# A change to a kernel

A Trainium2 kernel in Tile. Each change is traced through the code before it is run; then its result is given, and at the end why.

## The inputs

From the reference program:

~~~python
D_MODEL = 1024
BATCH = 1
SEQ = 256
DEPTH = 2
CHUNK = 64
Q_BLOCK = 128
HEAD_DIM = 64
N_HEADS_SB = 8
N_HEADS_DIFF = 4
N_HEADS_CHUNK = D_MODEL // HEAD_DIM
D_SB = N_HEADS_SB * HEAD_DIM
D_DIFF = N_HEADS_DIFF * 2 * HEAD_DIM
D_MIX = D_SB + D_DIFF
D_IN_EVEN = 3 * D_SB + 3 * D_DIFF
ROPE_THETA = 500000.0
ROT_DIM = HEAD_DIM // 4
LEFT_CHUNKS = 8
BAND = (LEFT_CHUNKS + 1) * CHUNK
REL_CLIP = 128
N_REL = 2 * REL_CLIP + 1
D_FF_DENSE = 2816
N_EXPERTS = 8
TOP_K = 2
D_FF_EXPERT = 3584
RMS_EPS = 1e-6
N_EVEN = (DEPTH + 1) // 2
N_ODD = DEPTH // 2
kernel_name = 'hybrid_stickbreak_diff_chunkband_moe_trunk'
F32 = jnp.float32
~~~

The reference program's inputs, by name, type and shape:

~~~text
x: float32 [1, 256, 1024]
positions: int32 [1, 256]
ev_attn_norm: float32 [1, 1024]
ev_w_in: float32 [1, 1024, 3072]
ev_q_norm: float32 [1, 64]
ev_k_norm: float32 [1, 64]
ev_lambda_q1: float32 [1, 64]
ev_lambda_k1: float32 [1, 64]
ev_lambda_q2: float32 [1, 64]
ev_lambda_k2: float32 [1, 64]
ev_subln: float32 [1, 128]
ev_w_out: float32 [1, 1024, 1024]
ev_ffn_norm: float32 [1, 1024]
ev_w_gate: float32 [1, 1024, 2816]
ev_w_up: float32 [1, 1024, 2816]
ev_w_down: float32 [1, 2816, 1024]
od_attn_norm: float32 [1, 1024]
od_w_qkv: float32 [1, 1024, 3072]
od_q_norm: float32 [1, 64]
od_k_norm: float32 [1, 64]
od_rel_bias: float32 [1, 16, 257]
od_w_out: float32 [1, 1024, 1024]
od_ffn_norm: float32 [1, 1024]
od_router: float32 [1, 1024, 8]
od_we_gate: float32 [1, 8, 1024, 3584]
od_we_up: float32 [1, 8, 1024, 3584]
od_we_down: float32 [1, 8, 3584, 1024]
~~~

## The kernel

This version passes the check below. Parts that the changes do not touch are left out, as marked.

~~~python
import math
from collections import deque
from contextlib import ExitStack, contextmanager
import concourse.bass as bass
import concourse.tile as tile
from concourse import mybir
from concourse._compat import with_exitstack
F32 = mybir.dt.float32
F32R = mybir.dt.float32r
BF = mybir.dt.bfloat16
I32 = mybir.dt.int32
U32 = mybir.dt.uint32
AF = mybir.ActivationFunctionType
OP = mybir.AluOpType
AX = mybir.AxisListType
EngineType = mybir.EngineType
P = 128
D = 1024
S = 256
T = S // P
KB = D // P
HD = 64
N_DF = 4
FFD = 2816
NE = 8
# ... lines 26 to 33 left out
C_GA0, C_GF0, C_GA1, C_GF1, C_HG, C_DG, C_FREQ, C_RG, C_LAM, C_SUB, C_END = 0, 8, 16, 24, 32, 34, 36, 44, 76, 332, 460
RAW_A, RAW_B, SPLIT = 7, 6, 5
MAIN, OV = 64, 32
GROUPS = P // OV
CAP = MAIN + OV
@with_exitstack
def kernel_body(ctx: ExitStack, tc: tile.TileContext, A: dict, out: bass.AP):
    nc = tc.nc
    consts = ctx.enter_context(tc.tile_pool(name="consts", bufs=1))
    raws = ctx.enter_context(tc.tile_pool(name="raws", bufs=RAW_A))
    wsp = ctx.enter_context(tc.tile_pool(name="wsp", bufs=SPLIT))
    sm = ctx.enter_context(tc.tile_pool(name="sm", bufs=2))
    wide = ctx.enter_context(tc.tile_pool(name="wide", bufs=1))
    psm = ctx.enter_context(tc.tile_pool(name="psm", bufs=2, space=bass.MemoryType.PSUM))
    def mm(o, lhsT, rhs, start, stop):
        nc.tensor.matmul(o, lhsT, rhs, start=start, stop=stop, skip_group_check=True)
# ... lines 50 to 57 left out
    ring = deque([(raws, "raw")] * RAW_A)
    once = set()
# ... lines 60 to 67 left out
    def load_cols(segs, pieces=1):
        raw = []
# ... lines 70 to 80 left out
    def load_rows(w, r0, nr, pieces=1):
        raw = []
# ... lines 83 to 91 left out
        raw = []
# ... lines 93 to 100 left out
    class Blocks:
        def __init__(self, raw):
            self.raw = raw
            self.parts = {}
# ... lines 105 to 121 left out
    class Feed:
        def __init__(self, loads):
            self.loads, self.raw, self.parts, self.at = iter(loads), [], [], 0
        def fill(self, n):
            while len(self.parts) <= n:
                if not self.raw:
                    load, step = next(self.loads, (None, 0))
# ... lines 129 to 136 left out
        def take(self, ahead=SPLIT - 1):
            self.fill(self.at + ahead)
            self.at += 1
            return self.parts[self.at - 1]
    COMPUTE = (EngineType.PE, EngineType.Activation, EngineType.DVE)
    @contextmanager
    def in_order():
        bb = nc.cur_bb
        before = bb.bb.instructions[-1] if bb.bb.instructions else None
# ... lines 146 to 149 left out
        last = {}
        for i in traced[start:]:
            branch = "Conditional" in type(i).__name__
            for engine in COMPUTE if branch else (i.engine,):
                if engine not in COMPUTE:
                    continue
                if engine in last:
                    tc.add_manual_dep(i, last[engine], mybir.DependencyInfo(
# ... lines 158 to 166 left out
    cst = consts.tile([P, C_LAM], F32, name="cst")
# ... lines 168 to 171 left out
    first = [raw_tile() for _ in range(2)]
# ... lines 173 to 186 left out
    ident = consts.tile([P, P], F32, name="ident")
    nc.gpsimd.memset(ident, 1.0)
    nc.gpsimd.affine_select(ident, ident, pattern=[[1, P]], compare_op=OP.is_equal, fill=0.0,
                            base=0, channel_multiplier=-1)
    def rstd_of(ss, n, w, scale=1.0, name="ry"):
# ... lines 192 to 196 left out
        nc.scalar.activation(y, u, AF.Exp, scale=-0.5)
# ... lines 198 to 205 left out
    class Norm:
        def __init__(self, gcol):
            self.hT = [wide.tile([P, KB, S], F32R, name="hT" + s) for s in "hl"]
            self.ss = sm.tile([P, T, 2], F32, name="xss")
            self.gcol = gcol
        def turn(self, kbs):
            for k in kbs[::2]:
                pt = bank("tr").rearrange("p (b s) -> p b s", b=2)
# ... lines 214 to 219 left out
                for b in range(2):
                    last = nc.vector.scalar_tensor_tensor(self.hT[1][:, k + b], pt[:, b], g[b],
                                                          self.hT[0][:, k + b].bitcast(F32), op0=OP.mult, op1=OP.subtract)
            return last.ins
        def squares(self, h, pool, tag, bufs=1):
# ... lines 225 to 227 left out
        def rstd(self):
            ss = sm.tile([P, T], F32, name="xs")
            nc.vector.tensor_tensor(ss, self.ss[:, :, 0], self.ss[:, :, 1], op=OP.add)
            self.rx = rstd_of(ss, D, T, name="rx")
        def __getitem__(self, i):
            t, kb = i
            return self.hT[0][:, kb, t * P:(t + 1) * P], self.hT[1][:, kb, t * P:(t + 1) * P]
    def trans_split(src, nkb, parts):
        for kb in range(0, nkb, 2):
            pt = bank("tr").rearrange("p (b s) -> p b s", b=2)
# ... lines 238 to 241 left out
    def trans_keep(src, dst, scale):
        for b in range(0, 4, 2):
            pt = bank("tr").rearrange("p (b s) -> p b s", b=2)
# ... lines 245 to 249 left out
    def products(norm, wb, plan=None, tag="mm"):
        o = [bank(tag) for _ in range(T)]
        for step in plan or [(t, range(KB)) for t in range(T)]:
            if callable(step):
                step()
            else:
                t, kbs = step
# ... lines 257 to 275 left out
        norm = norm()
# ... lines 277 to 283 left out
    def oT_tiles():
        return [wide.tile([P, KB, S], F32R, name="oT" + s) for s in "hl"]
# ... lines 286 to 288 left out
    with ExitStack() as ph:
        act = ph.enter_context(tc.tile_pool(name="act0", bufs=1, reuse_waits="tile"))
        norm = Norm(C_GA0)
# ... lines 292 to 308 left out
        def head_squares(o):
            ss = sm.tile([P, T, 8], F32, name="hss")
# ... lines 311 to 335 left out
        def diff_scores(hh):
# ... lines 337 to 349 left out
            for m in range(2):
# ... lines 351 to 354 left out
                for t, (a, w) in enumerate(SEG):
                    nc.scalar.activation(e[:, m, a:a + w], zs[m][:, a:a + w], AF.Exp, bias=mx[:, m, t:t + 1],
                                         scale=rm[:, t:t + 1], accum_out=sums[:, m, t:t + 1])
# ... lines 358 to 363 left out
            pt = bank("tr")
# ... lines 365 to 416 left out
        with in_order():
# ... lines 418 to 427 left out
            one = [range(b, b + 1) for b in range(2)]
# ... lines 429 to 440 left out
        nc.gpsimd.affine_select(smask, smask, pattern=[[1, P]], compare_op=OP.is_gt, fill=NEG, base=0,
                                channel_multiplier=-1)
        part = act.tile([P, 2, P], F32, name="part")
        nc.gpsimd.memset(part, -1.0)
        nc.gpsimd.affine_select(part[:, 0], part[:, 0], pattern=[[-1, P]], compare_op=OP.is_ge, fill=0.0, base=0,
                                channel_multiplier=1)
        both = act.tile([P, 2, P], F32R, name="both")
        nc.gpsimd.tensor_copy(both, part)
        suf, negones = both[:, 0], both[:, 1]
        identb = act.tile([P, P], BF, name="identb")
        nc.gpsimd.tensor_copy(identb, ident)
        late = act.tile([P, C_END - C_LAM], F32, name="late")
        nc.sync.dma_start(late, A["small"][:, C_LAM:])
        with tc.issue_after(turned[0]):
# ... lines 455 to 457 left out
            for t in range(T):
                nc.vector.tensor_scalar(ang[:, t, :], cst[:, C_FREQ:C_FREQ + 8], posf[:, t:t + 1], None, op0=OP.mult)
# ... lines 460 to 462 left out
            for nm, sh in (("cos", 0.25), ("sin", 0.0)):
# ... lines 464 to 466 left out
                nc.vector.tensor_scalar(kf, ang, 1.0 / (2.0 * math.pi), sh, op0=OP.mult, op1=OP.add)
                nc.vector.tensor_copy(ki, kf)
                nc.vector.tensor_copy(kf, ki)
                nc.vector.scalar_tensor_tensor(r, kf, -C1, ang, op0=OP.mult, op1=OP.add)
                nc.vector.scalar_tensor_tensor(r, kf, -C2, r, op0=OP.mult, op1=OP.add)
                if sh:
# ... lines 473 to 478 left out
        for m in range(2):
            for i, (nm, half) in enumerate((("cos", 0), ("sin", 1), ("cos", 1), ("sin", 0))):
                g = C_RG + m * ROT + half * 8
                nc.vector.tensor_tensor(rot[:, m, i], cs[nm], cst[:, None, g:g + 8].to_broadcast([P, T, 8]), op=OP.mult)
        dg = act.tile([P, 2], F32, name="dg")
        nc.vector.tensor_scalar(dg[:, 0:1], cst[:, C_DG:C_DG + 1], SCALE, None, op0=OP.mult)
        nc.vector.tensor_copy(dg[:, 1:2], cst[:, C_DG + 1:C_DG + 2])
# ... lines 486 to 519 left out
        acc = [[bank("mm") for _ in range(T)], [bank("za") for _ in range(T)]]
# ... lines 521 to 525 left out
        norm = last_rows(acc, four(oT, 0), Blocks(load_rows(w_out, 0, 4)), 4, lambda: Norm(C_GF0), (act, "sq"))
    with ExitStack() as ph:
        act = ph.enter_context(tc.tile_pool(name="act1", bufs=1, reuse_waits="tile"))
        wg, wu, wd = A["ev_w_gate"][0], A["ev_w_up"][0], A["ev_w_down"][0]
        acc = [[bank("za" if h else "zb") for t in range(T)] for h in range(2)]
        chunks = [(0, 256)] + [(c, 512) for c in range(256, FFD, 512)]
        def gate_up(c0, n, plan=None):
            a = act.tile([P, T, 512], F32, name="a", bufs=2)
# ... lines 534 to 542 left out
            for t in range(T):
                nc.scalar.activation(a[:, t, :n], g[t][:, :n], AF.Silu, scale=norm.rx[:, t:t + 1])
# ... lines 545 to 547 left out
            for t in range(T):
                nc.vector.scalar_tensor_tensor(a[:, t, :n], us[t], norm.rx[:, t:t + 1], a[:, t, :n],
                                               op0=OP.mult, op1=OP.mult)
            aT = [act.tile([P, 4, S], F32R, name="aT" + s, bufs=2) for s in "hl"]
# ... lines 552 to 554 left out
        for c0, n in chunks:
# ... lines 556 to 563 left out
        norm = last_rows(acc, pend[2], Blocks(load_rows(wd, pend[0], 4)), 4, lambda: Norm(C_GA1), (act, "a", 2))
    w_qkv, w_out = A["od_w_qkv"][0], A["od_w_out"][0]
    oT = oT_tiles()
    with ExitStack() as ph:
        act = ph.enter_context(tc.tile_pool(name="act2", bufs=1, reuse_waits="tile"))
        hg = act.tile([P, 2], F32, name="hg")
        nc.vector.tensor_scalar(hg[:, 0:1], cst[:, C_HG:C_HG + 1], SCALE, None, op0=OP.mult)
        nc.vector.tensor_copy(hg[:, 1:2], cst[:, C_HG + 1:C_HG + 2])
        rel = A["rel"]
        wr = act.tile([P, KB, NE], F32, name="wr")
        nc.scalar.dma_start(wr, A["router"])
        split_from(wr16[:, :, 0:NE], wr16[:, :, NE:], wr)
        def band_scores(pr, qT, kT, rq):
            hp = pr % 4
            rb = act.tile([P, 2, S], F32, name="rb", bufs=2)
            nc.gpsimd.dma_start(rb, bass.AP(tensor=rel.tensor, offset=rel.offset + 2 * pr * REL_W + 1,
                                            ap=[[1, P], [REL_W, 2], [1, S]]))
            nc.gpsimd.memset(rb[0:64, :, 0:64], NEG)
            zs = [ztile() for _ in range(2)]
            for j in range(2):
                ps = slice(j * HD, j * HD + HD)
                mm(zs[j][:, 0:P], qT[ps, hp, 0:P], kT[ps, hp, 0:P], True, False)
            for j in range(2):
                ps = slice(j * HD, j * HD + HD)
                mm(zs[j][:, P:384], qT[ps, hp, P:S], kT[ps, hp, :], False, True)
            e = act.tile([P, 2, 384], F32, name="e", bufs=2)
            mx = sm.tile([P, 2, T], F32, name="mx", bufs=4)
            sums = sm.tile([P, 2, T], F32, name="sums", bufs=4)
            eTs = []
            for j in range(2):
                for t, (a, w) in enumerate(SEG):
                    nc.vector.scalar_tensor_tensor(e[:, j, a:a + w], zs[j][:, a:a + w], rq[:, t, 2 * hp + j:2 * hp + j + 1],
                                                   rb[:, j, w - 1::-1], op0=OP.mult, op1=OP.add)
                    nc.vector.tensor_reduce(mx[:, j, t:t + 1], e[:, j, a:a + w], axis=AX.X, op=OP.max, negate=True)
                for t, (a, w) in enumerate(SEG):
# ... lines 599 to 601 left out
                for t, (a, w) in enumerate(SEG):
                    nc.vector.tensor_scalar(e[:, j, a:a + w], e[:, j, a:a + w], sums[:, j, t:t + 1], None, op0=OP.mult)
                pt = bank("tr")
                for b in range(3):
                    nc.tensor.transpose(pt[:, b * P:(b + 1) * P], e[:, j, b * P:(b + 1) * P], ident)
                eT = act.tile([P, 384], F32, name="eT", bufs=8)
                nc.scalar.activation(eT, pt[:, :384], AF.Copy)
                eTs.append(eT)
            return eTs
        def band_out(pr, eTs, v):
            hp = pr % 4
            ov = bank("tr")
            cs = [slice((2 * hp + j) * HD, (2 * hp + j + 1) * HD) for j in range(2)]
            for j in range(2):
                mm(ov[j * HD:(j + 1) * HD, 0:S], v[:, 0, cs[j]], eTs[j][:, 0:S], True, False)
            for j in range(2):
                mm(ov[j * HD:(j + 1) * HD, P:S], v[:, 1, cs[j]], eTs[j][:, S:384], False, True)
            split_from(oT[0][:, pr], oT[1][:, pr], ov[:, :S])
        QT, KT, RQ, V, E = {}, {}, {}, {}, {}
        def qk(half, plan=None):
            n8 = act.tile([P, 2, T, 512], F32, name="qkn", tag="n8")
            QT[half] = act.tile([P, 4, S], F32, name="qT")
            KT[half] = act.tile([P, 4, S], F32, name="kT")
# ... lines 625 to 631 left out
            o = products(norm, Blocks(load_cols([(w_qkv, D + half * 512, 512)])))
# ... lines 633 to 635 left out
            nc.vector.tensor_tensor(k4, k4, r.rearrange("p (t h) -> p t h", t=T)[:, :, :, None]
                                    .to_broadcast([P, T, 8, HD]), op=OP.mult)
# ... lines 638 to 640 left out
        def vv(half):
            V[half] = act.tile([P, T, 512], F32, name="v")
            keep(products(norm, Blocks(load_cols([(w_qkv, 2 * D + half * 512, 512)]))), V[half])
# ... lines 644 to 659 left out
        acc = [[bank("mm") for _ in range(T)], [bank("za") for _ in range(T)]]
# ... lines 661 to 667 left out
    eg, eu, ed = A["od_we_gate"][0], A["od_we_up"][0], A["od_we_down"][0]
    class Chunk:
        def __init__(self, e, c0, n, i):
            self.e, self.c0, self.n, self.i = e, c0, n, i
            self.last = c0 + n == FFE
    def order():
        found = []
        for e in range(0, NE, 2):
            at, num = [0, 0], [0, 0]
            for j, n in (((0, 512), (0, 1024), (1, 1536), (0, 2048), (1, 2048)) if e == 0 else ((0, 1536), (1, 2048), (0, 2048), (1, 1024), (1, 512)) if e == NE - 2 else ((0, 1536), (1, 1536), (0, 2048), (1, 2048))):
                found.append(Chunk(e + j, at[j], n, num[j]))
                at[j] += n
                num[j] += 1
# ... lines 681 to 686 stand in the diff
        nk = max(1, 2048 // n)
        def load():
            r = piece()[:, 0:nk * n].rearrange("p (k c) -> p k c", c=n)
            nc.sync.dma_start(r, w[k * P:(k + nk) * P, c0:c0 + n].rearrange("(kb p) c -> p kb c", p=P))
            return r
        return load
    def rows_piece(w, r0):
        def load():
            r = piece().rearrange("p (j c) -> p j c", j=2)
# ... lines 696 to 708 stand in the diff
        yield from downs(chunks[-1])
    class Pieces:
        def __init__(self, loads, skip=0):
            self.loads, self.tiles = iter(loads), deque()
            for _ in range(skip):
                next(self.loads)
        def more(self, n):
            for _ in range(n):
                load = next(self.loads, None)
                if load:
                    self.tiles.append(load())
        def take(self, n):
            return [self.tiles.popleft() for _ in range(n)]
    with ExitStack() as ph:
        act = ph.enter_context(tc.tile_pool(name="act3", bufs=1, reuse_waits="tile"))
        rawb = ph.enter_context(tc.tile_pool(name="rawb", bufs=RAW_B, reuse_waits="tile"))
        iota8 = act.tile([P, 8], F32, name="iota8")
# ... lines 726 to 732 stand in the diff
                                channel_multiplier=-1)
        nc.gpsimd.memset(ones, 1.0)
        quarter = act.tile([P, 2], F32, name="quarter")
# ... lines 736 to 741 stand in the diff
        pos = act.tile([P, T, NE], F32, name="pos")
# ... lines 743 to 768 stand in the diff
            h = n // 2
            return [(b, min(512, h - b)) for b in range(0, h, 512)]
        def over_width(n):
# ... lines 772 to 785 stand in the diff
                    to, cols = o[k * OV:(k + 1) * OV, 0:w], r[:, k * w:(k + 1) * w]
# ... lines 787 to 793 stand in the diff
                n = min(512, w - b)
                for i in range(n // P):
                    c, j = b + i // 2 * 256, i % 2
                    nc.tensor.transpose(pt[:, i * P:(i + 1) * P], a[:, c + j:c + 2 * P - 1 + j:2], ident)
                nc.scalar.activation(dst[:, b:b + n], pt[:, 0:n], AF.Copy)
        def turn_128(a, w, dst):
            for b in range(0, w, 2 * P):
                pt = banks(1)[0]
                n = min(2 * P, w - b) // P * 2
                for i in range(n):
                    c = b + i // 2 * P + i % 2
                    for h in range(2):
                        mm(pt[h * 64:(h + 1) * 64, i * P:(i + 1) * P], a[:, c:c + P - i % 2:2], ident, True, True)
                for h in range(2):
                    ps = slice(h * 64, (h + 1) * 64)
                    nc.scalar.activation(dst[ps, b:b + n * 64].rearrange("p (i g s) -> p i g s", i=n, g=2),
                                         pt[ps, 0:n * P].rearrange("p (i g q s) -> p i g q s", i=n, g=2, q=2)[:, :, :, h],
                                         AF.Copy)
        def blocks(i0, tiles, w, m):
            found = []
            for i, r in enumerate(tiles, i0):
                for j in range(2):
                    found.append((2 * i + j, r[:, j], (i % (w // 256) * 2 + j) * P + i // (w // 256) * m))
            return found
        def main_down(y, aT, i0, tiles, n, start, stop):
            for f, r, at in blocks(i0, tiles, n // 2, MAIN):
                for k in range(2):
                    mm(y[k * MAIN:(k + 1) * MAIN], aT[:, at:at + MAIN], r[:, k * 512:(k + 1) * 512],
                       start and f == 0, stop and f == n // P - 1)
        def over_down(y, aT, i0, tiles, n, start, stop):
            for f, r, at in blocks(i0, tiles, 256 if by_128(n) else over_width(n), OV):
                if by_128(n):
                    at = ((f // 4 * 2 + f % 2) * 2 + f // 2 % 2) * OV
                for k in range(GROUPS):
                    mm(y[k * OV:(k + 1) * OV, 0:256], aT[:, at:at + OV], r[:, k * 256:(k + 1) * 256],
                       start and f == 0, stop and f == n // P - 1)
        def sums():
            yx = act.tile([P, T, D], F32, name="yx")
            for t in range(T):
                nc.scalar.activation(yx[:, t], x[:, t], AF.Copy)
            room = wide.tile([P, 2, 1024], F32R, name="oTl")
            return (yx, room[:, 0].rearrange("p (i c) -> p i c", i=2),
                    room[:, 1, 0:2 * T * P].rearrange("p (e t s) -> p e t s", e=2, t=T),
# ... lines 837 to 852 stand in the diff
            def turn_over(self):
                pt = banks(1)[0][:, 0:T * P].rearrange("p (t s) -> p t s", t=T)
                with arm(self.rv):
                    self.turned(pt, OV, slice(MAIN, CAP))
                    for r in range(2):
                        nc.scalar.activation(total[3][:, r], pt, AF.Copy, scale=quarter[:, r:r + 1])
            def add_to(self, t, h, o):
                s = slice(h * 512, h * 512 + 512)
                yx = total[0][:, t, s]
                nc.vector.scalar_tensor_tensor(yx, o, comb[:, t, self.e:self.e + 1], yx, op0=OP.mult, op1=OP.add)
            def split(self):
                split_from(total[1][:, 0], total[1][:, 1], self.y)
            def split_over(self, yy):
                split_from(yy[:, 0], yy[:, 1], self.yo[:, 0:256])
            def main_sums(self, os, t, stop):
                for i in range(2):
                    for k in range(2):
                        ps = slice(k * MAIN, (k + 1) * MAIN)
                        mm(os[k], self.dT[ps, t], total[1][ps, i], i == 0, stop and i == 1)
            def over_sums(self, os, yy, start):
                for t in range(T):
                    for r in range(2):
                        for i in range(2):
                            for h in range(2):
                                ps = slice(h * P // 2, (h + 1) * P // 2)
                                mm(os[t][h][:, r * 256:(r + 1) * 256], total[3][ps, r, t], yy[ps, i], start and i == 0,
                                   i == 1)
            def add(self, t):
                os = banks(2)
# ... lines 882 to 884 left out
            def add_over(self, yy):
                self.split_over(yy)
                os = [banks(2) for _ in range(T)]
# ... lines 888 to 891 left out
            def finish(self, over):
                yy = split_room()
                self.split()
                with arm(self.rv):
                    over()
                    self.split_over(yy)
                os = [banks(2) for _ in range(T)]
                for t in range(T):
                    self.main_sums(os[t], t, self.rv is not None)
                with arm(self.rv):
                    self.over_sums(os, yy, False)
                for t in range(T):
                    for k in range(2):
                        self.add_to(t, k, os[t][k])
                        s = slice(k * 512, k * 512 + 512)
                        nc.sync.dma_start(out[t * P:(t + 1) * P, s], total[0][:, t, s])
        def split_room():
            pool, tag = ring[0]
            ring.rotate(-1)
            return pool.tile([P, 2, 2, 512], F32R, name=tag)[:, 0, :, 0:256]
        @contextmanager
        def arm(rv):
            if rv is None:
                yield
                return
            with tc.If(rv > MAIN):
                with in_order():
# ... lines 919 to 926 stand in the diff
            return found
        def activate(a, os, n, us=None):
            for o, (c, w) in zip(os, parts(n)):
                if us:
# ... lines 931 to 939 stand in the diff
                turn(turned.pop()[:, 0:n], n, aTs[0][i % 2])
            def turn_over(i):
                n = chunks[i].n
                (turn_128 if by_128(n) else turn)(ao, over_width(n), aTs[1][i % 2])
            def down(i, turns=None):
                q = chunks[i]
                x, cuts = found[q.e], spans(q.n // 256)
                for p, (i0, m) in enumerate(cuts):
                    dn = feed.take(m)
                    final = q.last and p == len(cuts) - 1
                    main_down(x.y, aTs[0][i % 2], i0, dn, q.n, q.i == 0, q.last)
                    def over():
                        over_down(x.yo, aTs[1][i % 2], i0, dn, q.n, q.i == 0, q.last)
                    if turns and not p:
                        turn_main(turns)
                    if final and i == len(chunks) - 1:
                        x.finish(over)
# ... lines 957 to 959 left out
                        yy = act.tile([P, 2, 512], F32R, name="a")[:, :, 0:256]
                    same = turns and not p and chunks[turns].e == q.e
                    with arm(x.rv):
                        over()
                        if same:
                            turn_over(turns)
                        if final:
                            x.add_over(yy)
                    if turns and not p and not same:
                        with arm(found[chunks[turns].e].rv):
                            turn_over(turns)
# ... lines 971 to 982 stand in the diff
                            mid[2]()
# ... lines 984 to 990 stand in the diff
            for i, q in enumerate(chunks):
                x, n = found[q.e], q.n
                done = first and not i
                before = ready.pop() if ready else None
                m = len(parts(n))
                ow = over_width(n)
                part = ao[:, 0:ow]
                def gate():
                    turned.insert(0, act.tile([P, 1024], F32, name="a"))
                    activate(turned[0], g, n)
                if done:
                    turned.append(act.tile([P, 1024], F32, name="a"))
                else:
                    g = banks(m)
# ... lines 1005 to 1010 stand in the diff
                    a = turned[0]
                    if done:
                        g = banks(1)
                        first(g[0], 0)
                        nc.scalar.activation(a[:, 0:n // 2], g[0][:, 0:n // 2], AF.Copy)
                    activate(a, u, n, True)
                def up_over():
                    if done:
                        go = banks(1)[0]
                        first(go, 1)
                        nc.scalar.activation(part, go[:, 0:ow], AF.Copy)
# ... lines 1022 to 1045 stand in the diff
            end = [ring.pop() for _ in range(2)]
            ring.extend([(rawb, "rawb")] * RAW_B)
            ring.extend(end)
            yield lambda: load_cols([(eg[0], 0, 512)]), 2
        feed = Feed(loads())
        rooms = []
        flow = ExitStack()
        flow.enter_context(in_order())
        aT = four(oT, 1)
        def out_rows(h, f):
            for t in range(T):
                ts = slice(t * P, (t + 1) * P)
                mm3(acc[h][t], (aT[0][:, f, ts], aT[1][:, f, ts]), w2[f][h], False, f == 3)
        w2 = []
        for f in range(4):
# ... lines 1061 to 1066 stand in the diff
        pieces = Pieces(pieces_of(), 2)
        pieces.more(RAW_A + RAW_B - 2)
        feed.fill(5)
        out_rows(1, 1)
        norm.turn(LOW)
        feed.fill(6)
        out_rows(1, 2)
        out_rows(1, 3)
        norm.squares(0, act, "a")
# ... lines 1076 to 1081 stand in the diff
                for kb in kbs:
                    mm(pz, wr16[:, kb], norm.hT[j][:, kb], kb == 0 and j == 0, kb == KB - 1 and j == 1)
        g = [bank("mm") for _ in range(T)]
        wg = []
        def gate(t, p):
            if len(wg) <= p:
                wg.append(feed.take(0))
            for i in range(2):
                kb = 2 * p + i
                mm3(g[t], norm[t, kb], wg[p][i], kb == 0, kb == KB - 1)
        logits(LOW)
        gate(0, 0)
# ... lines 1094 to 1098 left out
        zT = act.tile([P, 512], F32, name="a")[0:2 * NE, 0:S]
        nc.vector.tensor_copy(zT, pz)
        gate(1, 1)
        pl = bank("zb")[:, :T * NE].rearrange("p (t e) -> p t e", t=T)
        for t in range(T):
            for i in range(2):
                mm(pl[:, t], zT[:, t * P:(t + 1) * P], ident[0:2 * NE, i * NE:(i + 1) * NE], i == 0, i == 1)
        gate(0, 2)
        m8 = act.tile([P, T, 8], F32, name="m8")
        i8 = act.tile([P, T, 8], U32, name="i8")
        if8 = act.tile([P, T, 8], F32, name="if8")
        for t in range(T):
            nc.vector.max(out=m8[:, t], in_=pl[:, t])
        for t in range(T):
            nc.vector.max_index(out=i8[:, t], in_max=m8[:, t], in_values=pl[:, t])
        nc.vector.tensor_copy(if8, i8)
        oh = act.tile([P, T, 2, 8], F32, name="oh")
        for t in range(T):
            nc.vector.tensor_tensor(oh[:, t], iota8[:, None, :].to_broadcast([P, 2, 8]),
                                    if8[:, t, 0:2, None].to_broadcast([P, 2, 8]), op=OP.is_equal)
        selb = act.tile([P, T, NE], BF, name="selb")
        nc.vector.tensor_tensor(selb, oh[:, :, 0], oh[:, :, 1], op=OP.add)
        nc.vector.tensor_tensor(sel, oh[:, :, 0], oh[:, :, 1], op=OP.add)
# ... lines 1122 to 1127 stand in the diff
        mm(pp[:, 0], tri, selb[:, 0], True, True)
        mm(pp[:, 1], tri, selb[:, 1], True, False)
        mm(pp[:, 1], ones, selb[:, 0], False, True)
        mm(pp[:, 2], ones, selb[:, 0], True, False)
        mm(pp[:, 2], ones, selb[:, 1], False, True)
        gate(1, 2)
        gate(0, 3)
        nc.vector.tensor_copy(pos, pp[:, 0:T])
# ... lines 1136 to 1142 stand in the diff
        nc.vector.tensor_copy(most, mo)
        for t in range(T):
            nc.scalar.activation(gt[:, t, 1:2], gt[:, t, 0:1], AF.Exp, scale=norm.rx[:, t:t + 1])
        act_set("silu_and_others")
# ... lines 1147 to 1155 stand in the diff
        for t in range(T):
            nc.vector.tensor_scalar(comb[:, t], oh[:, t, 0], gt[:, t, 2:3], None, op0=OP.mult)
            nc.vector.scalar_tensor_tensor(comb[:, t], oh[:, t, 1], gt[:, t, 3:4], comb[:, t], op0=OP.mult, op1=OP.add)
        st2 = wide.tile([P, 2, 1024], F32, name="hTh")
        aTs = [[st2[:, i] for i in range(2)], [sh[:, i] for i in range(2)]]
        rooms.append(act.tile([P, KB, CAP], F32, name="xg"))
# ... lines 1162 to 1169 stand in the diff
            w, n, ss = (OV, GROUPS, slice(MAIN, CAP)) if g else (MAIN, 2, slice(0, MAIN))
# ... lines 1171 to 1193 stand in the diff
    import numpy as np
    import concourse.bacc as _bacc
    import concourse.tile as _tile
    from concourse.bass_utils import run_bass_kernel_spmd as _run
    nc = _bacc.Bacc("TRN2", target_bir_lowering=False, num_devices=1)
    one = {n: np.asarray(a)[0] for n, a in inputs.items()}
    arrays = {n: np.ascontiguousarray(inputs[n]) for n in _BIG}
    arrays["x"] = np.ascontiguousarray(one["x"])
    arrays["positions"] = np.ascontiguousarray(one["positions"].reshape(T, P).T)
    arrays["router"] = np.ascontiguousarray(one["od_router"].reshape(KB, P, NE).transpose(1, 0, 2))
    arrays["rel"] = np.pad(one["od_rel_bias"], ((0, 0), (0, REL_W - one["od_rel_bias"].shape[1])), mode="edge")
    def every(row):
        return np.broadcast_to(row, (P, row.shape[0]))
    freq = np.power(THETA, -np.arange(0, ROT, 2) / ROT).astype(np.float32)
    arrays["small"] = np.ascontiguousarray(np.concatenate(
        [one[n].reshape(KB, P).T for n in ("ev_attn_norm", "ev_ffn_norm", "od_attn_norm", "od_ffn_norm")]
        + [np.tile(one[n], 2)[:, None] for n in ("od_q_norm", "od_k_norm")]
        + [np.tile(np.concatenate([np.ones(ROT, np.float32), one[n][ROT:]]), 2)[:, None]
           for n in ("ev_q_norm", "ev_k_norm")]
        + [every(freq)] + [every(one[n][:ROT]) for n in ("ev_q_norm", "ev_k_norm")]
        + [every(one[n]) for n in ("ev_lambda_q1", "ev_lambda_k1", "ev_lambda_q2", "ev_lambda_k2", "ev_subln")],
        axis=1))
# ... lines 1216 to 1218 left out
    out = nc.dram_tensor("out_0", (S, D), F32, kind="ExternalOutput").ap()
# ... lines 1220 to 1222 left out
    return r.results[0]["out_0"].reshape(1, S, D)
~~~

## The check

Each version is built for the chip and then run in the instruction-level simulator with its race detector on. The run must end, and the outputs must be finite and agree with the reference within bounds. A version can fail by a data race, a semaphore race, a deadlock, NaN or inf, wrong values, a read of memory that it has not written, or a refusal by the build. The simulator fills memory that was never written with NaN and refuses most reads of bytes that still belong to an earlier tile. Tile gives a tile its slot at its first write; tiles of one tag take their slots in the order in which the code first writes them, while other ready work may be reordered; a deadlock over slots is found when the kernel is built. The race detector takes semaphore waits and drains, with what follows from them, as order. Queue order serves between TensorE's matmuls and transposes, except in the row-tile case below; on another engine it does not order a compute instruction's write after an earlier compute instruction's read, whatever the distance. It also counts as data races, when nothing orders them, two engines on one PSUM bank and 32-partition quadrant, reads included; two matmuls from different row tiles of one tiling mode into one bank and quadrant; and two Pool instructions in which different Q7 cores both read or both write the same 16 partitions, the cores being counted from each operand's start partition. A wait on an engine's compute instruction covers its earlier compute instructions. Most reads of SBUF or PSUM bytes last written under another tensor's name are refused, padding included.

## Change 1, to the kernel above

~~~diff
--- before.py
+++ after.py
@@ -681,6 +681,13 @@
             assert at == [FFE, FFE]
         return found
     chunks = order()
+    def starts(i):
+        q = chunks[i + 1] if i + 1 < len(chunks) else None
+        if not q or q.i or (q.e % 2 and q.e > 1):
+            return []
+        return [q.e] if q.e == 1 else [q.e, q.e + 1]
+    def spans(n):
+        return [(i, min(4, n - i)) for i in range(0, n, 4)]
     def piece():
         return raw_tile().rearrange("p a b -> p (a b)")
     def cols_piece(w, c0, n, k):
@@ -696,13 +703,24 @@
             nc.sync.dma_start(r, w[r0:r0 + 2 * P, :].rearrange("(p j) c -> p j c", j=2))
             return r
         return load
+    def brought(es):
+        def load():
+            r = piece()
+            for j, e in enumerate(es):
+                nc.gpsimd.indirect_dma_start(out=r[0:CAP, j * D:(j + 1) * D], out_offset=None, in_=stored[:, :],
+                                             in_offset=bass.IndirectOffsetOnAxis(ap=lists[e][0][0:CAP, 0:1], axis=0))
+            return r
+        return load
     def pieces_of():
         def downs(q):
             for r in range(q.c0, q.c0 + q.n, 2 * P):
                 yield rows_piece(ed[q.e], r)
-        for q, before in zip(chunks, [None] + chunks):
-            for w in (eg[q.e], eu[q.e]):
-                for k in range(0, KB, max(1, 2048 // q.n)):
+        for i, (q, before) in enumerate(zip(chunks, [None] + chunks)):
+            nk = max(1, 2048 // q.n)
+            for up, w in enumerate((eg[q.e], eu[q.e])):
+                for k in range(0, KB, nk):
+                    if up and starts(i) and k == spans(KB // nk)[-1][0] * nk:
+                        yield brought(starts(i))
                     yield cols_piece(w, q.c0, q.n, k)
             if before:
                 yield from downs(before)
@@ -726,7 +744,7 @@
         nc.gpsimd.iota(iota8, pattern=[[1, 8]], base=0, channel_multiplier=0, allow_small_or_imprecise_dtypes=True)
         slots = act.tile([P, CAP], F32, name="slots")
         nc.gpsimd.iota(slots, pattern=[[1, CAP]], base=0, channel_multiplier=0, allow_small_or_imprecise_dtypes=True)
-        both = act.tile([P, 2, P], BF, name="both", tag="disp", bufs=2)
+        both = act.tile([P, 2, P], BF, name="both", tag="disp")
         tri, ones = both[:, 0], both[:, 1]
         nc.gpsimd.memset(tri, 1.0)
         nc.gpsimd.affine_select(tri, tri, pattern=[[1, P]], compare_op=OP.is_gt, fill=0.0, base=0,
@@ -736,6 +754,9 @@
         nc.gpsimd.memset(quarter, 0.0)
         for k in range(GROUPS):
             nc.gpsimd.memset(quarter[k * OV:(k + 1) * OV, k % 2:k % 2 + 1], 1.0)
+        token = act.tile([P, T, 2], F32, name="token")
+        nc.gpsimd.iota(token[:, :, 0], pattern=[[P, T]], base=0, channel_multiplier=1,
+                       allow_small_or_imprecise_dtypes=True)
         comb = act.tile([P, T, NE], F32, name="comb")
         sel = act.tile([P, T, NE], F32, name="sel")
         selx = act.tile([P, T, NE], F32, name="selx")
@@ -743,26 +764,30 @@
         count = act.tile([P, NE], I32, name="count")
         most = act.tile([P, 1], I32, name="most")
         aos = act.tile([P, 512], F32, name="aos")
-        def dispatch(e):
-            dt = act.tile([P, T, CAP], F32, name="disp", bufs=2)
-            dx = act.tile([P, T, CAP], F32, name="dispx")
-            for o, value in ((dx, selx), (dt, sel)):
+        def one_hot(o, e, value):
+            for t in range(T):
+                nc.vector.tensor_scalar(o[:, t], slots, pos[:, t, e:e + 1], value[:, t, e:e + 1], op0=OP.is_equal,
+                                        op1=OP.mult)
+            return o
+        def hot(e):
+            return one_hot(act.tile([P, T, CAP], F32, name="disp"), e, sel)
+        def scaled(xg, o, k):
+            nc.vector.tensor_tensor(xg[:, k:k + 4], o[:, :, 0:CAP],
+                                    cst[:, C_GF1 + k:C_GF1 + k + 4, None].to_broadcast([P, 4, CAP]), op=OP.mult)
+        def gather(dx, xg, k):
+            o = banks(1)[0].rearrange("p (b s) -> p b s", b=4)
+            for b in range(4):
                 for t in range(T):
-                    nc.vector.tensor_scalar(o[:, t], slots, pos[:, t, e:e + 1], value[:, t, e:e + 1], op0=OP.is_equal,
-                                            op1=OP.mult)
-            return dt, dx
-        class Rows:
-            def __init__(self, e, room):
-                self.dt, self.dx = dispatch(e)
-                self.xg = room
-            def gather(self, kbs):
-                o = banks(1)[0].rearrange("p (b s) -> p b s", b=4)
-                for b, kb in enumerate(kbs):
-                    for t in range(T):
-                        mm(o[:, b, 0:CAP], x[:, t, kb * P:(kb + 1) * P], self.dx[:, t], t == 0, t == T - 1)
-                k = kbs[0]
-                nc.vector.tensor_tensor(self.xg[:, k:k + 4], o[:, :, 0:CAP],
-                                        cst[:, C_GF1 + k:C_GF1 + k + 4, None].to_broadcast([P, 4, CAP]), op=OP.mult)
+                    mm(o[:, b, 0:CAP], x[:, t, (k + b) * P:(k + b + 1) * P], dx[:, t], t == 0, t == T - 1)
+            scaled(xg, o, k)
+        def list_of(es, hots):
+            o = banks(1)[0][:, 0:2 * len(es)].rearrange("p (e v) -> p e v", v=2)
+            for j, d in enumerate(hots):
+                for t in range(T):
+                    mm(o[0:CAP, j], d[:, t], token[:, t], t == 0, t == T - 1)
+            for j, e in enumerate(es):
+                nc.vector.tensor_copy(lists[e][0][0:CAP], o[0:CAP, j, 0:1])
+                nc.vector.tensor_copy(lists[e][1][0:CAP], o[0:CAP, j, 1:2])
         def rows_in(tiles):
             return [r[:, i] for r in tiles for i in range(r.shape[1])]
         def parts(n):
@@ -772,14 +797,14 @@
             return n // GROUPS
         def by_128(n):
             return n % (2 * 512) != 0
-        def main_cols(o, rows, tiles, n, kb0):
+        def main_cols(o, xg, tiles, n, kb0):
             for b, (c, w) in zip(o, parts(n)):
                 for kb, r in enumerate(rows_in(tiles), kb0):
                     for k in range(2):
                         at = k * n // 2 + c
-                        mm(b[k * MAIN:(k + 1) * MAIN, 0:w], rows.xg[:, kb, 0:MAIN], r[:, at:at + w],
+                        mm(b[k * MAIN:(k + 1) * MAIN, 0:w], xg[:, kb, 0:MAIN], r[:, at:at + w],
                            kb == 0, kb == KB - 1)
-        def over_cols(o, rows, tiles, n, kb0):
+        def over_cols(o, xg, tiles, n, kb0):
             w = over_width(n)
             for kb, r in enumerate(rows_in(tiles), kb0):
                 for k in range(GROUPS):
@@ -787,7 +812,7 @@
                     if by_128(n):
                         to = to.rearrange("p (s c) -> p s c", c=P)
                         cols = r.rearrange("p (s c) -> p s c", c=512)[:, :, k * P:(k + 1) * P]
-                    mm(to, rows.xg[:, kb, MAIN:CAP], cols, kb == 0, kb == KB - 1)
+                    mm(to, xg[:, kb, MAIN:CAP], cols, kb == 0, kb == KB - 1)
         def turn(a, w, dst):
             for b in range(0, w, 512):
                 pt = banks(1)[0]
@@ -837,16 +862,21 @@
                     room[:, 1, 2 * T * P:4 * T * P].rearrange("p (r t s) -> p r t s", r=2, t=T))
         class Expert:
             def __init__(self, e, rv):
-                self.e, self.rv = e, rv
-                self.y, self.yo = ys[e % 2], yos[e % 2]
-            def room(self):
-                self.rows = Rows(self.e, rooms[self.e % 2])
+                self.e, self.rv, self.dt = e, rv, None
+                self.y, self.yo, self.xg = ys[e % 2], yos[e % 2], rooms[e % 2]
+            def rows_from(self, r):
+                for k in (0, 4):
+                    pt = banks(1)[0].rearrange("p (b s) -> p b s", b=4)
+                    for b in range(4):
+                        nc.tensor.transpose(pt[:, b, 0:CAP], r[0:CAP, (k + b) * P:(k + b + 1) * P], ident[0:CAP, 0:CAP])
+                    scaled(self.xg, pt, k)
             def turned(self, o, n, ss):
                 for t in range(T):
                     for k in range(0, P, n):
-                        mm(o[k:k + n, t], self.rows.dt[:, t, ss], ident, True, True)
+                        mm(o[k:k + n, t], self.dt[:, t, ss], ident, True, True)
             def turn(self):
                 self.dT = total[2][:, self.e % 2]
+                self.dt = self.dt or hot(self.e)
                 pt = banks(1)[0][:, 0:T * P].rearrange("p (t s) -> p t s", t=T)
                 self.turned(pt, MAIN, slice(0, MAIN))
                 nc.scalar.activation(self.dT, pt, AF.Copy)
@@ -919,8 +949,6 @@
                     yield
         total = []
         at = [0]
-        def spans(n):
-            return [(i, min(4, n - i)) for i in range(0, n, 4)]
         def banks(n, use=True):
             found = [spin[(at[0] + i) % len(spin)] for i in range(n)]
             at[0] += n * use
@@ -931,9 +959,9 @@
                     nc.vector.tensor_tensor(a[:, c:c + w], o[:, 0:w], a[:, c:c + w], op=OP.mult)
                 else:
                     nc.scalar.activation(a[:, c:c + w], o[:, 0:w], AF.Silu)
-        def experts(rows, feed, first, rvs):
+        def experts(dt, feed, first, rvs, lists_in=None):
             found = [Expert(e, rvs[e] if rvs else None) for e in range(NE)]
-            found[0].rows = rows
+            found[0].dt, late = dt, []
             ao, turned, ready = aos, [], []
             def turn_main(i):
                 n = chunks[i].n // 2
@@ -971,12 +999,14 @@
                     feed.more(m)
                 if q.last:
                     ready.append(x)
-            def cols(x, main, over, n, mid=None, end=None):
+            def cols(x, main, over, n, mid=None, end=None, early=None):
                 cuts = spans(KB // max(1, 2048 // n))
                 nk = max(1, 2048 // n)
                 for p, (i0, m) in enumerate(cuts):
+                    if early and p == len(cuts) - 1:
+                        early()
                     tiles = feed.take(m)
-                    main_cols(main, x.rows, tiles, n, i0 * nk)
+                    main_cols(main, x.xg, tiles, n, i0 * nk)
                     if mid and not p:
                         mid[0]()
                         with arm(mid[1]):
@@ -984,7 +1014,7 @@
                     if p == len(cuts) - 1:
                         end[0]()
                     with arm(x.rv):
-                        over_cols(over, x.rows, tiles, n, i0 * nk)
+                        over_cols(over, x.xg, tiles, n, i0 * nk)
                         if p == len(cuts) - 1:
                             end[1]()
                     feed.more(m)
@@ -1005,6 +1035,8 @@
                     go = banks(1)[0]
                     mid = (lambda: turn_main(0), found[0].rv, lambda: turn_over(0)) if i == 1 else None
                     cols(x, g, go, n, mid, (gate, lambda: nc.scalar.activation(part, go[:, 0:ow], AF.Silu)))
+                if late:
+                    late.pop().turn_over()
                 if before:
                     before.add(0)
                 def up():
@@ -1022,24 +1054,29 @@
                     nc.vector.tensor_tensor(part, uo[:, 0:ow], part, op=OP.mult)
                 u = banks(m)
                 uo = banks(1)[0]
-                cols(x, u, uo, n, None, (up, up_over))
+                es, rows = starts(i), []
+                def scale_rows():
+                    rows.extend(feed.take(1))
+                    for j, e in enumerate(es):
+                        r = rows[0][0:CAP, j * D:(j + 1) * D]
+                        nc.scalar.activation(r, r, AF.Copy, scale=lists[e][1][0:CAP])
+                cols(x, u, uo, n, None, (up, up_over), scale_rows if es else None)
+                for j, e in enumerate(es):
+                    found[e].rows_from(rows[0][:, j * D:(j + 1) * D])
+                if es:
+                    feed.more(1)
                 if before:
                     before.add(1)
+                if i == 1 and lists_in:
+                    lists_in()
                 if q.last:
                     if not total:
                         total.extend(sums())
                     x.turn()
-                to = chunks[i + 1] if i + 1 < len(chunks) else None
-                nxt = found[to.e] if to and to.i == 0 else None
-                if nxt:
-                    nxt.room()
+                    late.append(x)
                 if i:
                     down(i - 1, i)
-                if q.last:
-                    x.turn_over()
-                if nxt:
-                    nxt.rows.gather(range(0, 4))
-                    nxt.rows.gather(range(4, 8))
+            late.pop().turn_over()
             down(len(chunks) - 1)
         def loads():
             yield lambda: load_rows(w_out, 512, 4), 2
@@ -1061,6 +1098,12 @@
             w2.append(feed.take(1))
             out_rows(0, f)
         residual(acc, 0)
+        lists = [[act.tile([P, 1], U32, name=f"to{e}"), act.tile([P, 1], F32, name=f"rs{e}")] for e in range(NE)]
+        stored = ph.enter_context(tc.tile_pool(name="rows", bufs=1, space=bass.MemoryType.DRAM)).tile(
+            [S, D], F32, name="stored")
+        def store(h):
+            s = slice(h * 512, h * 512 + 512)
+            nc.sync.dma_start(stored[:, s].rearrange("(t p) c -> p t c", p=P), x[:, :, s])
         norm = Norm(C_GF1)
         out_rows(1, 0)
         feed.fill(4)
@@ -1076,6 +1119,8 @@
         residual(acc, 1)
         feed.fill(7)
         pieces.more(2)
+        for h in range(2):
+            store(h)
         pz = psm.tile([2 * NE, S], F32, name="zb")
         def logits(kbs):
             for j in range(2):
@@ -1122,6 +1167,7 @@
         gt = act.tile([P, T, 4], F32, name="gt")
         nc.vector.tensor_tensor(gt[:, :, 0], m8[:, :, 1], m8[:, :, 0], op=OP.subtract)
         norm.rstd()
+        nc.vector.tensor_copy(token[:, :, 1], norm.rx)
         for t in range(T):
             nc.vector.tensor_scalar(selx[:, t], sel[:, t], norm.rx[:, t:t + 1], None, op0=OP.mult)
         pp = bank("zb")[:, :(T + 1) * NE].rearrange("p (t e) -> p t e", t=T + 1)
@@ -1136,7 +1182,9 @@
         st = wide.tile([P, 2, 1024], F32, name="oTh")
         rooms.append(st[:, 1, 0:KB * CAP].rearrange("p (k s) -> p k s", s=CAP))
         spin = [bank("tr") for _ in range(2)]
-        rows = Rows(0, rooms[0])
+        dx = one_hot(act.tile([P, T, CAP], F32, name="dispx"), 0, selx)
+        dt0 = hot(0)
+        hot1 = one_hot(act.tile([P, T, CAP], F32, name="hot"), 1, sel)
         nc.vector.tensor_copy(count, pp[:, T])
         mo = act.tile([P, 1], F32, name="mo")
         nc.vector.tensor_reduce(mo, pp[:, T], axis=AX.X, op=OP.max)
@@ -1147,9 +1195,10 @@
         sh = st[:, 0].rearrange("p (t c) -> p t c", t=T)
         nc.scalar.activation(sh[:, 0], g[0], AF.Silu, scale=norm.rx[:, 0:1])
         gate(1, 3)
-        rows.gather(range(0, 4))
+        gather(dx, rooms[0], 0)
         nc.scalar.activation(sh[:, 1], g[1], AF.Silu, scale=norm.rx[:, 1:2])
-        rows.gather(range(4, 8))
+        gather(dx, rooms[0], 4)
+        list_of([1], [hot1])
         nc.vector.tensor_scalar(gt[:, :, 2:3], gt[:, :, 1:2], 1.0, None, op0=OP.add)
         nc.vector.reciprocal(gt[:, :, 2:3], gt[:, :, 2:3])
         nc.vector.tensor_tensor(gt[:, :, 3:4], gt[:, :, 1:2], gt[:, :, 2:3], op=OP.mult)
@@ -1162,8 +1211,8 @@
         spin.extend(bank("mm") for _ in range(2))
         ys = [bank("za") for _ in range(2)]
         yos = [bank("zb") for _ in range(2)]
-        later = [(wsp, "w")] * SPLIT + [(wide, "hTl")] + [(act, "yx"), (wide, "oTl")]
-        once.update(tag for _, tag in [(act, "yx"), (wide, "oTl")])
+        later = [(wsp, "w")] * SPLIT + [(wide, "hTl")] + [(act, "yx")]
+        once.update(["yx", "oTl"])
         ring.extendleft(reversed(later))
         pieces.more(len(later))
         def first(o, g):
@@ -1171,23 +1220,32 @@
             h = 512 // n
             for t in range(T):
                 for k in range(n):
-                    mm(o[k * w:(k + 1) * w, 0:h], rows0.dt[:, t, ss], sh[:, t, k * h:(k + 1) * h],
+                    mm(o[k * w:(k + 1) * w, 0:h], dt0[:, t, ss], sh[:, t, k * h:(k + 1) * h],
                        t == 0, t == T - 1)
-        rows0 = rows
+        def lists_in():
+            hots = wide.tile([P, 2, 1024], F32, name="oTl").rearrange("p a b -> p (a b)")
+            hots = hots[:, 0:(NE - 2) * T * CAP].rearrange("p (e t s) -> p e t s", e=NE - 2, t=T)
+            for e in range(2, NE):
+                one_hot(hots[:, e - 2], e, sel)
+            list_of(range(2, NE), [hots[:, e] for e in range(NE - 2)])
+            ring.append((wide, "oTl"))
+            pieces.more(1)
         rvs = [nc.values_load(count[0:1, e:e + 1], min_val=0, max_val=S) for e in range(NE)]
-        experts(rows, pieces, first, rvs)
+        experts(dt0, pieces, first, rvs, lists_in)
         flow.close()
         rv = nc.values_load(most[0:1, 0:1], min_val=0, max_val=S)
         for done in range(CAP, S, CAP):
             with tc.If(rv > done):
                 nc.vector.tensor_scalar(pos, pos, -float(CAP), None, op0=OP.add)
                 with in_order():
-                    rows = Rows(0, rooms[0])
-                    rows.gather(range(0, 4))
-                    rows.gather(range(4, 8))
+                    one_hot(dx, 0, selx)
+                    for k in (0, 4):
+                        gather(dx, rooms[0], k)
+                    for e in range(1, NE):
+                        list_of([e], [one_hot(hot1, e, sel)])
                     pieces = Pieces(pieces_of())
                     pieces.more(len(ring))
-                    experts(rows, pieces, None, None)
+                    experts(hot(0), pieces, None, None)
 _BIG = ("ev_w_in", "ev_w_out", "ev_w_gate", "ev_w_up", "ev_w_down", "od_w_qkv", "od_w_out",
         "od_we_gate", "od_we_up", "od_we_down")
 def kernel(**inputs):
~~~

### Trace

1. Diff in order.
- `starts(i)` names the experts whose rows must arrive during chunk i. `spans` moves up unchanged.
- `brought(es)` takes a ring tile and issues a Pool indirect DMA from DRAM `stored`, indexed by `lists[e][0]`. `pieces_of` yields it among the up pieces.
- `both` and the one-hot tag `disp` drop from two buffers to one.
- `token` [P,T,2] F32 is new: an iota in column 0, `norm.rx` in column 1.
- `dispatch` and `Rows` become `one_hot`, `hot`, `scaled`, `gather`, `list_of`. `main_cols` and `over_cols` take `xg`.
- `Expert` gains `dt`, `xg` and `rows_from` (PE transposes of 96 rows, then the scaled copy). `turn` makes its own `dt`.
- `experts` gains `late`, `early`, `scale_rows`, `lists_in`; `turn_over` moves to the next chunk.
- `lists`, `stored` and `store(h)` are new. `hot1`, `dx`, `dt0` are made before the gating. `oTl` leaves `later` and joins the ring in `lists_in`.
- The overflow loop is rebuilt.

2. Position of the row loads in the piece stream. The chunks of the first pair are `((0, 512), (0, 1024), (1, 1536), (0, 2048), (1, 2048))`; the sums are 3584 for both experts, as the assert wants. For i = 0, `chunks[1]` has q.i = 1, so `starts(0)` is []. For i = 1, `chunks[2]` is expert 1 with q.i = 0, and `starts(1)` is [1]. For i = 4 the next chunk opens expert 2, giving [2, 3]. Expert 3's own opening gives [], by `q.e % 2 and q.e > 1`.
Chunk 0 has nk = 4 and k = 0, 4, so gate is pieces 0 and 1 and up is 2 and 3. Chunk 1 has nk = 2: gate is 4 to 7. For up, `spans(KB // nk)` = spans(4) = [(0, 4)], and the last start is 0. At k = 0 the generator yields `brought([1])`, which is piece 8. Up follows as 9 to 12, and chunk 0's downs as 13 and 14.

3. Does the consumer agree? In `cols` for chunk 1's up, cuts is [(0, 4)], so p = 0 is also last; `early()` takes one tile and then `feed.take(4)` follows. That matches pieces 8 and 9 to 12. For chunk 4, nk = 1 and spans(8) = [(0, 4), (4, 4)]; the row piece stands before k = 4, and `early` runs at p = 1. Consistent.

4. When is each load traced? `Pieces.more` does `self.tiles.append(load())`, so the DMA is recorded at that call. The calls, in order: `pieces = Pieces(pieces_of(), 2)` discards pieces 0 and 1. `pieces.more(RAW_A + RAW_B - 2)` is 7 + 6 - 2 = 11 loads, pieces 2 to 12. Piece 8 is inside. So the Pool DMA
`in_offset=bass.IndirectOffsetOnAxis(ap=lists[e][0][0:CAP, 0:1], axis=0)` with e = 1, and `in_=stored[:, :]`, is issued at that point.

5. Who has written those bytes by then? `lists` is built just after `residual(acc, 0)`, as bare `act.tile` calls with no write. `stored` is a bare DRAM tile. The printed writers of `lists[1]` are the two `tensor_copy` lines in `list_of`. The first call is `list_of([1], [hot1])`, after `gate(1, 3)`, which is after the routing, long after the 11 loads. The writers of `stored` are `store(h)`, called after `residual(acc, 1)`, `feed.fill(7)` and `pieces.more(2)`. Both come later in program order than the indirect DMA.

6. Could the scheduler put the write first? Dependencies come from access history in trace order: the DMA reads `lists[1][0]` with no earlier writer, so there is nothing to wait for, and the later copy becomes a write after that read. The order is pinned the wrong way round. The same holds for `stored`. `in_order()` adds edges only for PE, Activation and DVE, in traced order, so it does not move the Pool DMA after the list. The left-out body of `raw_tile` only supplies the destination and cannot write either source.
The offsets would therefore be unwritten bytes, and the rows unwritten DRAM. No `bounds_check` is given either.

7. Contrast with the other list uses. Before `lists_in`, the calls load 11 + 2 = 13 pieces (to 14), then `len(later)` = 5 + 1 + 1 = 7 (to 21), then refills as chunks 0 and 1 are taken. `brought([2, 3])`: chunk 2 has 16 columns, 15 to 30, and 4 downs, 31 to 34. Chunk 3 has 16 and 6, to 56. Chunk 4's gate is 57 to 64, its first up half 65 to 68, and the rows are piece 69. About 35 pieces have been loaded by the end of chunk 1, so these lists are written in time. In the overflow loop `list_of` runs before `Pieces(pieces_of())`. Only the first [1] is early.

8. Remaining places. `disp` with one buffer: `both` is last read by the `pp` matmuls, before `hot(0)` writes the slot. Expert 0's `dt` is last read in `late.pop().turn_over()` in chunk 4's gate; `x.turn()` of expert 1, which calls `hot(1)`, comes later in chunk 4. No slot cycle there.

9. Empty slots of a list: a column of the one-hot with no token gives index 0 and scale 0 from the matmul, so row 0 is fetched and `AF.Copy` with that scale zeroes it. Rows 0 to 95 are written by the DMA and only `r[0:CAP]` is transposed against `ident[0:CAP, 0:CAP]`. Four blocks of 128 fp32 fill one 2 KiB bank, and only 0:CAP of each is read. Token values up to 255 convert exactly to U32.

10. `lists_in` room: 6 * 2 * 96 = 1152 columns of 2048 in `oTl`; each hot is written before `list_of` reads it. The output is [96, 12] in one bank. Its copies are two per expert, PSUM to SBUF on VectorE, which the Trainium skill's PSUM page allows for one PSUM input.

11. Weighing. One fault is certain on every schedule: piece 8 gathers through an index list that has no writer yet, from a DRAM tile that has no writer yet. It is met early in the MoE phase, before any expert arithmetic. The builder might refuse a tile read before its first write, since a slot is given only then; the printed lines do not show such a check. The likely form is a read of never-written memory, with a garbage index going out of bounds as the same class. Wrong values or NaN would come only after it.

Verdict before the run: it reads memory that it has not written, or goes out of bounds (chance of passing: 4 in 100).

### Result

The version deadlocked.

~~~text
DeadlockException: Deadlock detected!
Tile oTl_4845 (needed by I-4850, InstActivation from kernel.py::882) is waiting for a slot of tag 'oTl' (without tag= or offset=, a tile's tag is its name) of pool 'wide' (bufs=1); all of that tag's slots are held by oTl_4658.
Tile raw_4840 (needed by I-4841, InstDMACopy from kernel.py::697) is waiting for a slot of tag 'raw' (without tag= or offset=, a tile's tag is its name) of pool 'raws' (bufs=7); all of that tag's slots are held by raw_4582, raw_4660, raw_4662, raw_4746, raw_4748, raw_4750, raw_4838.
Tile w_4920 (needed by I-4921, InstDMACopy from kernel.py::703) is waiting for a slot of tag 'w' (without tag= or offset=, a tile's tag is its name) of pool 'wsp' (bufs=5); all of that tag's slots are held by w_4664, w_4699, w_4701, w_4703, w_4705.
Tile hTl_4988 (needed by I-4989, InstDMACopy from kernel.py::703) is waiting for a slot of tag 'hTl' (without tag= or offset=, a tile's tag is its name) of pool 'wide' (bufs=1); all of that tag's slots are held by hTl_4744.
Tile rawb_5033 (needed by I-5034, InstDMACopy from kernel.py::697) is waiting for a slot of tag 'rawb' (without tag= or offset=, a tile's tag is its name) of pool 'rawb' (bufs=6); all of that tag's slots are held by rawb_4785, rawb_4787, rawb_4789, rawb_4791, rawb_4829, rawb_4831.
If the tiles on a line above must be live at the same time, raise bufs= for their tag or give some of them another tag.
  line 1278, in kernel: with _tile.TileContext(nc) as tc:
~~~

## Trying a fix

`ring.append((wide, "oTl"))` in `lists_in` sets the deadlock off. Nineteen slots stand before it, so after pieces 33 to 51 that tile, oTl_4658, holds piece 52, a down weight of chunk 2. At i = 3 `sums()` makes oTl_4845, and I-4850, `turn`'s activation, needs its slot before `down(2, 3)` runs. The `over_down` reads of piece 52 sit in an `If` that `in_order` puts behind I-4850. The raw, w, hTl and rawb lines are loads queued behind this. The slot must carry a piece consumed before `sums()`: put at the front, it does. The trace's steps 4 to 6 hold too: piece 8 gathers before `lists[1]` and `stored` are written. Moved behind chunk 0's downs it becomes piece 14, and must be loaded after `list_of([1], [hot1])`.

~~~diff
--- before.py
+++ after.py
@@ -720,9 +720,11 @@
             for up, w in enumerate((eg[q.e], eu[q.e])):
                 for k in range(0, KB, nk):
-                    if up and starts(i) and k == spans(KB // nk)[-1][0] * nk:
+                    if up and i > 1 and starts(i) and k == spans(KB // nk)[-1][0] * nk:
                         yield brought(starts(i))
                     yield cols_piece(w, q.c0, q.n, k)
             if before:
                 yield from downs(before)
+            if i == 1:
+                yield brought(starts(i))
         yield from downs(chunks[-1])
     class Pieces:
@@ -1061,9 +1063,11 @@
                         r = rows[0][0:CAP, j * D:(j + 1) * D]
                         nc.scalar.activation(r, r, AF.Copy, scale=lists[e][1][0:CAP])
-                cols(x, u, uo, n, None, (up, up_over), scale_rows if es else None)
-                for j, e in enumerate(es):
-                    found[e].rows_from(rows[0][:, j * D:(j + 1) * D])
-                if es:
+                def place_rows():
+                    for j, e in enumerate(es):
+                        found[e].rows_from(rows[0][:, j * D:(j + 1) * D])
                     feed.more(1)
+                cols(x, u, uo, n, None, (up, up_over), scale_rows if es and i > 1 else None)
+                if es and i > 1:
+                    place_rows()
                 if before:
                     before.add(1)
@@ -1077,4 +1081,7 @@
                 if i:
                     down(i - 1, i)
+                if i == 1:
+                    scale_rows()
+                    place_rows()
             late.pop().turn_over()
             down(len(chunks) - 1)
@@ -1119,5 +1126,5 @@
         residual(acc, 1)
         feed.fill(7)
-        pieces.more(2)
+        pieces.more(1)
         for h in range(2):
             store(h)
@@ -1215,5 +1222,5 @@
         once.update(["yx", "oTl"])
         ring.extendleft(reversed(later))
-        pieces.more(len(later))
+        pieces.more(len(later) + 1)
         def first(o, g):
             w, n, ss = (OV, GROUPS, slice(MAIN, CAP)) if g else (MAIN, 2, slice(0, MAIN))
@@ -1229,5 +1236,5 @@
                 one_hot(hots[:, e - 2], e, sel)
             list_of(range(2, NE), [hots[:, e] for e in range(NE - 2)])
-            ring.append((wide, "oTl"))
+            ring.appendleft((wide, "oTl"))
             pieces.more(1)
         rvs = [nc.values_load(count[0:1, e:e + 1], min_val=0, max_val=S) for e in range(NE)]
~~~

Slot `oTl` now takes piece 32, read in `down(1, 2)` at i = 2, so `sums()` finds it free. Only pieces 2 to 13 are loaded before expert 1's list exists; piece 14 follows both the list and `store`. Stream and consumer both place it after chunk 0's downs. Twenty-one pieces over nineteen lasting slots is the earlier kernel's balance. The left-out `raw_tile`, the SBUF total and the untested indirect DMA remain as risks, so passing is only somewhat more likely than failing. Chance of passing: 57 in 100.

The patched version passed the check.

The run confirms that the patched version builds and passes in the simulator; it was not run on a chip. The patch cures the fault for the check. No run tested a hunk alone, so the need to move expert 1's row load is argued, not proven. Given up are expert 1's fetch ahead of chunk 1's up weights, which the change had added, and one early load; the indirect load of the rows stays. The ring count relies on a guess at the left-out `raw_tile`: that `once` tags are not put back.

## Why change 1 failed

The deciding rule comes from the check's text and the message: tiles of one tag are first written in code order, and a single slot passes on only after its last reader. A reader that `in_order` holds behind the next tile's first use closes a cycle. Before the change `oTl` stood in `later`, was loaded as piece 22 and was read in chunk 2's up, ahead of `sums()`.

For the row load the rule is that a read traced before any write has nothing to wait for. Before the change no indirect load existed. What the early gather would have done was not run.

On a chip. The build stops while the instructions are being ordered, so no program exists and nothing reaches a chip.

The trace in hindsight. Step 10 checked the columns of the `lists_in` room and that each hot is written before it is read, not its slot; step 8's "No slot cycle there" covered `disp` alone. No step followed `ring.append((wide, "oTl"))` to its load, or asked which `oTl` comes next. Step 1 noted that `oTl` "joins the ring" and left it. Step 7 already had most of the numbers: pieces up to 21 loaded before the refills, and chunk 3 with its downs ending at piece 56.

The finding of steps 4 to 6 counts correctly: piece 8 is loaded before `list_of([1], [hot1])` and `store`. The build stopped before it could show, and the patched version moves that load. Step 11 and the verdict erred in taking it for the outcome, because a slot cycle stops the build before any simulated read.

To carry over. When a change moves a single-slot tag to another place in a rotating ring, count which piece lands there and check that nothing orders its last reader behind the first write of the next tile of that tag. Under `in_order`, a reader on a compute engine traced after that write can be held so.
